# A change to a kernel

A Trainium2 kernel in Tile. Each change is traced through the code before it is run; then its result is given, and at the end why.

## The inputs

From the reference program:

~~~python
D_MODEL = 1024
BATCH = 1
SEQ = 1024
DEPTH = 2
N_MIXERS = 4
DN_ALPHA = (2.0 * DEPTH) ** 0.25
DN_BETA = (8.0 * DEPTH) ** -0.25
LN_EPS = 1e-5
GDN_HEADS = 8
GDN_DK = D_MODEL // GDN_HEADS
GDN_DV = D_MODEL // GDN_HEADS
GDN_CONV = 4
GDN_CHUNK = 64
RET_HEADS = 4
RET_DK = D_MODEL // RET_HEADS
RET_DV = 2 * D_MODEL // RET_HEADS
RET_CHUNK = 128
RET_ROPE_BASE = 10000.0
GMLP_CHUNK = 128
GMLP_WIDTH = 2 * D_MODEL
GMLP_GROUPS = 8
SB_HEADS = 16
SB_DH = D_MODEL // SB_HEADS
SB_BLOCK = 128
FFN_HIDDEN = ((8 * D_MODEL // 3 + 255) // 256) * 256
FFN_CONV = 3
kernel_name = 'hybrid_interleaved_gdn_ret_gmlp_sb_trunk'
F32 = jnp.float32
_drawn_inputs = setup_inputs
def setup_inputs(seed: int = 0) -> dict:
    key = jax.random.key(seed)
    ks = jax.random.split(key, 32)
    D, F = D_MODEL, FFN_HIDDEN
    def nrm(i, shape, scale):
        return jax.random.normal(ks[i], shape, F32) * scale
    gdn_qkv = 2 * GDN_HEADS * GDN_DK + GDN_HEADS * GDN_DV
    gdn_in = gdn_qkv + GDN_HEADS * GDN_DV + 2 * GDN_HEADS
    ret_in = 2 * RET_HEADS * RET_DK + 2 * RET_HEADS * RET_DV
    a_vals = jax.random.uniform(ks[14], (GDN_HEADS,), F32, 1.0, 16.0)
    dt = jnp.exp(jax.random.uniform(ks[15], (GDN_HEADS,), F32, math.log(1e-3), math.log(1e-1)))
    return {
        'x': nrm(0, (BATCH, SEQ, D), 1.0),
        'c': nrm(1, (BATCH, D), 1.0),
        'cond_w': nrm(2, (D, D), D ** -0.5),
        'cond_b': nrm(3, (D,), 0.01),
        'ada_w': nrm(4, (DEPTH, D, 6 * D), 0.1 * D ** -0.5),
        'ada_b': nrm(5, (DEPTH, 6 * D), 0.01),
        'ln_g': 1.0 + nrm(6, (DEPTH, 2, D), 0.02),
        'ln_b': nrm(7, (DEPTH, 2, D), 0.02),
        'ffn_up': nrm(8, (DEPTH, D, 2 * F), D ** -0.5),
        'ffn_conv_w': nrm(9, (DEPTH, FFN_CONV, F), FFN_CONV ** -0.5),
        'ffn_conv_b': nrm(10, (DEPTH, F), 0.01),
        'ffn_down': nrm(11, (DEPTH, F, D), DN_BETA * F ** -0.5),
        'gdn_w_in': nrm(12, (D, gdn_in), D ** -0.5),
        'gdn_conv_w': nrm(13, (GDN_CONV, gdn_qkv), GDN_CONV ** -0.5),
        'gdn_a_log': jnp.log(a_vals),
        'gdn_dt_bias': dt + jnp.log(-jnp.expm1(-dt)),
        'gdn_norm_w': 1.0 + nrm(16, (GDN_DV,), 0.02),
        'gdn_w_out': nrm(17, (GDN_HEADS * GDN_DV, D), DN_BETA * (GDN_HEADS * GDN_DV) ** -0.5),
        'ret_w_in': nrm(18, (D, ret_in), D ** -0.5),
        'ret_w_out': nrm(19, (RET_HEADS * RET_DV, D), DN_BETA * (RET_HEADS * RET_DV) ** -0.5),
        'gmlp_w_in': nrm(20, (D, 2 * GMLP_WIDTH), D ** -0.5),
        'gmlp_ln_g': 1.0 + nrm(21, (GMLP_WIDTH,), 0.02),
        'gmlp_ln_b': nrm(22, (GMLP_WIDTH,), 0.02),
        'gmlp_w_s': nrm(23, (GMLP_GROUPS, GMLP_CHUNK, GMLP_CHUNK), GMLP_CHUNK ** -0.5),
        'gmlp_b_s': 1.0 + nrm(24, (GMLP_GROUPS, GMLP_CHUNK), 0.01),
        'gmlp_w_out': nrm(25, (GMLP_WIDTH, D), DN_BETA * GMLP_WIDTH ** -0.5),
        'sb_w_in': nrm(26, (D, 3 * D), D ** -0.5),
        'sb_w_out': nrm(27, (D, D), DN_BETA * D ** -0.5),
    }
def setup_inputs(seed=0):
    import zlib
    import numpy as np
    out = dict(_drawn_inputs(seed))
    spreads = {}
    factors = {'cond_b': 32.393, 'ada_b': 4.77, 'ffn_conv_b': 8.0, 'gdn_norm_w': 22.961}
    for name, (base, spread) in spreads.items():
        noise = np.random.default_rng([zlib.crc32(name.encode()), seed]).standard_normal(out[name].shape)
        drawn = base * np.exp(spread * noise) if base else spread * noise
        out[name] = __import__('jax').numpy.asarray(drawn.astype(out[name].dtype))
    for name, factor in factors.items():
        out[name] = (out[name] * factor).astype(out[name].dtype)
    return out
~~~

## The kernel

This version passes the check below. Parts that the changes do not touch are left out, as marked.

~~~python
import math
from contextlib import ExitStack, nullcontext
import numpy as np
import concourse.bass as bass
from concourse import mybir
from concourse._compat import with_exitstack
F32 = mybir.dt.float32
F32R = mybir.dt.float32r
AF = mybir.ActivationFunctionType
ALU = mybir.AluOpType
AX = mybir.AxisListType
P = 128
D = 1024
S = 1024
KT = D // P
HALF = 512
NCH = S // P
GH = 8
RH = 4
F = 2816
NF = F // P
HP = 3000
ABLK = ("11", "12", "22", "S1", "S2", "S3", "S4")
ALPHA = 4.0 ** 0.25
BAL = {"r11": 0, "r12": 0, "r22": 0, "rS1": 0, "rS2": 0, "rS3": 0, "rS4": 0, "rw21": 0, "rwT1": 0, "rwT2": 0, "rwT3": 0, "rwT4": 0, "rn": 0, "rh": 1, "011": 0, "012": 0, "022": 0, "0S1": 0, "0S2": 0, "0S3": 0, "0S4": 0, "0w21": 0, "0wT1": 0, "0wT2": 0, "0wT3": 0, "0wT4": 0, "0n": 1, "0h": 0, "f11": 0, "f12": 0, "f22": 0, "fS1": 0, "fS2": 0, "fS3": 0, "fS4": 0, "fw21": 0, "fwT1": 0, "fwT2": 0, "fwT3": 0, "fwT4": 0, "fn": 1, "fh": 0, "gw": 0, "gh": 0, "gn": 3, "b1": 0, "b2": 0, "b3": 0, "b4": 0, "bT": 0, "ba": 0, "rw11": 0, "rw22": 0, "0w11": 0, "0w22": 0, "fw11": 0, "fw22": 0}
LN_EPS = 1e-5
@with_exitstack
def trunk_kernel(ctx: ExitStack, tc, A):
    nc = tc.nc
    pe, act, dve, pool, sp = nc.tensor, nc.scalar, nc.vector, nc.gpsimd, nc.sync
    cp = ctx.enter_context(tc.tile_pool(name="cp", bufs=1))
    sb = ctx.enter_context(tc.tile_pool(name="sb", bufs=1))
    ps = ctx.enter_context(tc.tile_pool(name="ps", bufs=4, space=bass.MemoryType.PSUM))
    dr = ctx.enter_context(tc.tile_pool(name="dr", bufs=1, space=bass.MemoryType.DRAM))
    BUFS = {"hTa": 8, "hTb": 8, "qkv": 24, "aux": 4, "auh": 8, "lane": 4, "cv": 4, "ada": 1,
            "wr": 2, "wh": 2, "wl": 2, "t2": 3, "sm": 14, "sm2": 6, "st": 8, "s8": 6, "S": 4, "qx": 3, "fs": 1, "xT": 2}
    def tl(tag, shape, dt=F32, name=None):
        return sb.tile(shape, dt, tag=tag, name=name or tag, bufs=BUFS[tag])
    def two(tag, dt=F32, name=None):
        if tag in ("qkv", "auh"):
            return tl(tag, [P, HALF], dt, name), tl(tag, [P, HALF], dt, name)
        t = tl(tag, [P, 2, HALF], dt, name)
        return t[:, 0], t[:, 1]
    def ct(name, shape, dt=F32):
        return cp.tile(shape, dt, tag=name, name=name)
    def acc_tile():
        return ps.tile([P, HALF], F32, tag="acc", name="acc", bufs=4)
    def mm_tile():
        return ps.tile([P, HALF], F32, tag="mm", name="mm", bufs=2)
    def sc_tile():
        return ps.tile([P, HALF], F32, tag="sc", name="sc", bufs=2)
    def acc4():
        return [acc_tile(), acc_tile(), acc_tile(), acc_tile()]
    def bc(ap, n):
        return ap.unsqueeze(2).to_broadcast([ap.shape[0], ap.shape[1], n])
    def bm(ap, n):
        return ap.unsqueeze(1).to_broadcast([ap.shape[0], n, ap.shape[1]])
    def v4(ap):
        return ap.rearrange("p (c f) -> p c f", f=P)
    def flat(ap):
        return ap.rearrange("p a b -> p (a b)")
    def hs(half):
        return slice(half * HALF, (half + 1) * HALF)
    xs = [dr.tile([S, D], F32, tag=f"xs{i}", name=f"xs{i}") for i in range(3)]
    oTd = [dr.tile([GH, P, S], F32, tag="oTd0", name="oTd0")]
    def split(dst_h, dst_l, src, eng=dve):
        act.activation(dst_h, src, AF.Copy)
        eng.tensor_tensor(dst_l, src, dst_h, ALU.subtract)
    anchor = {}
    def after(key):
        return tc.issue_after(anchor[key].ins) if key in anchor else nullcontext()
    def kn(ap):
        return ap.rearrange("p (k n) -> p k n", n=P)
    def load_w(src, tags=("wh", "wl"), raw="wr", eng=dve):
        wr = tl(raw, [P, D])
        anchor["w"] = sp.dma_start(wr, src)
        wh = tl(tags[0], [P, D], F32R, name="wh")
        wl = tl(tags[1], [P, D], F32R, name="wl")
        split(wh, wl, wr, eng)
        return kn(wh), kn(wl)
    def mm3(acc, w, k, hl, first, last, mm=pe.matmul):
        wh, wl = w
        mm(acc, wl[:, k], hl[0], start=first, stop=False)
        mm(acc, wh[:, k], hl[1], start=False, stop=False)
        mm(acc, wh[:, k], hl[0], start=False, stop=last)
# ... lines 86 to 88 left out
    def bg_step(tile=mm_tile):
        bg_ps[0] = tile
        if bg:
            bg.pop(0)()
    def gemm_feat(src, hT_, step=True):
        w = load_w(src)
        accs = [acc_tile() for _ in hT_]
        for a, ht in zip(accs, hT_):
            for k in range(KT):
                mm3(a, w, k, ht[k], k == 0, k == KT - 1)
        if step:
            bg_step(acc_tile)
        return accs
# ... lines 102 to 115 left out
    def col_sum(a, tile=None):
        pt = (tile or mm_tile)()
        for j in range(4 * len(a)):
            pe.matmul(pt[:, j:j + 1], a[j // 4][:, j % 4 * P:j % 4 * P + P], ones[:, 0:1], start=True, stop=True)
        return pt
    def by_cols(banks, w, v, k):
        for j, bank in enumerate(banks):
            pe.matmul(bank[:, 0:1], w[:, j * P:(j + 1) * P], v[:, k:k + 1], start=(k == 0), stop=(k == KT - 1))
# ... lines 124 to 139 left out
    def vcol(name):
        a, n = VC[name]
        return vc[:, a:a + n]
# ... lines 143 to 151 left out
    def bias_cols(i, j):
        return ada_b[:, i * 48 + j * 8:i * 48 + j * 8 + 8]
    def row_load(src, key=None, eng=sp, tag="auh"):
        t = two(tag, F32, "rowb")
        with after(key):
            for hf in range(2):
                eng.dma_start(t[hf], src[:, hs(hf)].to_broadcast([P, HALF]))
        return t
# ... lines 160 to 207 left out
    def fold(i, which, ln_idx):
        sh, sc = vecs[i, 3 * which], vecs[i, 1 + 3 * which]
        g = ln_gc[:, ln_idx * 8:ln_idx * 8 + 8]
        b = ln_bc[:, ln_idx * 8:ln_idx * 8 + 8]
        scale = ct(f"fs{i}{which}", [P, KT])
        shift = ct(f"fh{i}{which}", [P, KT])
        dve.tensor_mul(scale, sc, g)
        dve.tensor_mul(shift, sc, b)
        dve.tensor_add(shift, shift, sh)
        return scale, shift
    def build_one(tag, xts, scale, shift, f, eng=dve):
        pt = mm_tile()
        for t in range(4):
            pe.transpose(pt[:, t * P:(t + 1) * P], xts[t][:, f * P:(f + 1) * P], ident)
        tmp = tl("t2", [P, HALF])
        act.activation(tmp, pt, AF.Identity, bias=shift[:, f:f + 1], scale=scale[:, f:f + 1])
        ht = two(tag, F32R, "hT")
        split(ht[0], ht[1], tmp, eng)
        return ht
    def build_hT(tag, xts, scale, shift, fr=range(KT)):
        return [build_one(tag, xts, scale, shift, f) for f in fr]
    def load_row(src, half, t, key=None, tag="lane"):
        xt = tl(tag, [P, D], name="xt")
        r0 = half * HALF + t * P
        with after(key), after("w" if key is None else None):
            sp.dma_start(xt, src[r0:r0 + P, :])
        return xt
    def mma(acc, t, a, w, first, last, mm):
        sl = slice(t * P, (t + 1) * P)
        mm(acc, a[1][:, sl], w[0], start=first, stop=False)
        mm(acc, a[0][:, sl], w[1], start=False, stop=False)
        mm(acc, a[0][:, sl], w[0], start=False, stop=last)
    def add_row(st, col, xv, c):
        dve.scalar_tensor_tensor(xv, xv, ALPHA, c, ALU.mult, ALU.add, accum_out=st[:, col:col + 1])
    def row_stats(st, xt):
        dve.tensor_tensor(st[:, 2:3], st[:, 0:1], st[:, 1:2], ALU.add)
        dve.tensor_scalar(st[:, 2:3], st[:, 2:3], -1.0 / D, None, ALU.mult)
        for h2 in range(2):
            act.activation(sc_tile(), xt[:, hs(h2)], AF.Square, bias=st[:, 2:3], accum_out=st[:, 4 + h2:5 + h2])
        dve.tensor_tensor(st[:, 4:5], st[:, 4:5], st[:, 5:6], ALU.add)
        dve.tensor_scalar(st[:, 4:5], st[:, 4:5], 1.0 / D, LN_EPS, ALU.mult, ALU.add)
        pool.tensor_tensor(st[:, 3:4], st[:, 4:5], mhalf[:, 0:1], ALU.pow)
    def row_bn(st, xt, mv):
        dve.bn_aggr(mv[:, 0:2], st)
        dve.tensor_scalar(mv[:, 2:3], mv[:, 1:2], LN_EPS, None, ALU.add)
        pool.tensor_tensor(mv[:, 3:4], mv[:, 2:3], mhalf[:, 0:1], ALU.pow)
    def normalize(xt, st, on_act):
        if on_act:
            dve.tensor_tensor(st[:, 2:3], st[:, 2:3], st[:, 3:4], ALU.mult)
            act.activation(xt, xt, AF.Identity, bias=st[:, 2:3], scale=st[:, 3:4])
        else:
            dve.tensor_scalar(xt, xt, st[:, 2:3], st[:, 3:4], ALU.add, ALU.mult)
# ... lines 260 to 268 left out
        def mmt(acc, t, hl, w, kk, first, last):
            sl = slice(t * P, (t + 1) * P)
            wh, wl = w
            ns = slice(kk * 4, kk * 4 + 4)
            pe.matmul(acc, hl[1][:, sl], wh[:, ns], start=first, stop=False)
            pe.matmul(acc, hl[0][:, sl], wl[:, ns], start=False, stop=False)
            pe.matmul(acc, hl[0][:, sl], wh[:, ns], start=False, stop=last)
# ... lines 276 to 315 left out
    def ln_store(half, t, xts, dst, key):
        r0 = half * HALF + t * P
        anchor[key] = act.dma_start(dst[r0:r0 + P, :], xts[t])
    def gain_rows(n, key, tag="auh"):
        return [row_load(A[nm][n:n + 1, :], key, sp, tag) for nm in ("ln_g", "ln_b")]
    xg = [dr.tile([S, D], F32, tag=f"xg{i}", name=f"xg{i}") for i in range(3)]
    def ln_hooks(half, xts, tag, vecs2, out, dst, key, npool=0):
        def build(f):
            out.append(build_one(tag, xts, *vecs2(), f, pool if f < npool else dve))
        return ([lambda f=f: build(f) for f in range(KT)]
                + [lambda t=t: ln_store(half, t, xts, dst, key) for t in range(4)])
    def build_T(B, xts, scale, shift, tags):
        tags = dict(zip(("T1", "T2", "T3", "T4", "22"), tags))
        tags["12"] = tags["T1"]
        for nm in tags:
            B[nm] = [None] * 4
        def put(nm, k, src, eng=dve):
            t = two(tags[nm], F32R, nm)
            split(t[0], t[1], src, eng)
            B[nm][k] = t
        def load(f, tag):
            pt = mm_tile()
            for t in range(4):
                pe.transpose(pt[:, t * P:(t + 1) * P], xts[t][:, f * P:(f + 1) * P], ident)
            tmp = tl(tag, [P, HALF], name="bt")
            act.activation(tmp, pt, AF.Identity, bias=shift[:, f:f + 1], scale=scale[:, f:f + 1])
            return tmp
        def joined(hl):
            pt = mm_tile()
            for n, t in enumerate(hl):
                pe.matmul(pt, ident_r, t, start=n == 0, stop=n == 1)
            return pt
# ... lines 348 to 353 left out
        def rest():
            for k in range(4):
                t1, b22 = raw[k]
                x11 = joined(B["11"][k])
                dve.tensor_sub(b22, b22, t1)
                put("T3", k, b22)
                dve.tensor_add(b22, b22, x11)
                put("T2", k, b22)
                dve.tensor_sub(t1, t1, x11)
                put("T1", k, t1)
                dve.tensor_sub(b22, joined(B["21"][k]), b22)
                put("T4", k, b22)
# ... lines 366 to 369 left out
    def conv_half(tile_idx, acc, half, o, prev):
        raw = tl("cv", [P, 516], name="raw")
        if half == 0:
            pool.memset(raw[:, 0:3], 0.0)
        else:
            pool.tensor_copy(raw[:, 0:3], prev[:, HALF:HALF + 3])
        act.activation(raw[:, 3:515], acc, AF.Copy)
        w = gdn_cw[:, tile_idx * 4:tile_idx * 4 + 4]
# ... lines 378 to 385 left out
    def ssq_tile(ti, tr):
        o = feats[ti]
        r = ssq[ti] = ct(f"ssq{ti}", [P, NCH])
        for half in range(2):
            pt = acc_tile()
            sq = tl("cv", [P, 516], name="sq")
            for c in range(4):
                cs = slice(c * P, (c + 1) * P)
                tr(pt[:, cs], o[half][:, cs])
            for c in range(4):
                n = half * 4 + c
                cs = slice(c * P, (c + 1) * P)
                act.activation(sq[:, cs], pt[:, cs], AF.Square, accum_out=r[:, n:n + 1])
        if ti < GH:
# ... lines 400 to 409 left out
    def load_first(n):
        ti = first[n]
        src = A["gdn_wab"] if ti is None else A["gdn_wqkv"][ti]
        ws.append(load_w(src, ("wh", "wl") if n < 2 else ("aux", "aux"), "hTa"))
    def mod_loads(g):
        w = mw[g] = [tl("hTb" if g < 2 else "qkv", [P, HALF] if g > 1 else [P, 2, HALF], name="mvw") for _ in range(4 if g < 2 else 8)]
        for j, t in enumerate(w):
            sp.dma_start(t, A["ada0"][g][:, 2 * j:2 * j + 2] if g < 2 else A["ada0"][g][:, j])
    def mod_cols(g):
        w = mw[g]
        n = 2 * P if g == 0 else HALF
        a = tl("t2", [P, HALF], name="mva")[:, 0:n]
        bank = [sc_tile(), sc_tile()] if g == 0 else None
        for k in range(KT):
            wk = w[k // 2][:, k % 2] if g < 2 else w[k]
            if k == 0:
                dve.tensor_scalar(a, wk[:, 0:n], e[:, 0:1], None, ALU.mult)
            else:
                dve.scalar_tensor_tensor(a, wk[:, 0:n], e[:, k:k + 1], a, ALU.mult, ALU.add)
            if g == 0:
                by_cols(bank, wk[:, n:], e, k)
        pt = mm_tile()
        for j in range(n // P):
            pe.matmul(pt[:, j:j + 1], a[:, j * P:(j + 1) * P], ones[:, 0:1], start=True, stop=True)
        c = slice(2 * g, 2 * g + 2)
        dve.scalar_tensor_tensor(sc1[:, c], pt[:, 0:2], 1.0, bias_cols(0, 1)[:, c], ALU.add, ALU.add)
        if g == 0:
            for j in range(2):
                dve.tensor_add(sh1[:, j:j + 1], bank[j][:, 0:1], bias_cols(0, 0)[:, j:j + 1])
        else:
            dve.tensor_add(sh1[:, c], pt[:, 2:4], bias_cols(0, 0)[:, c])
    xT = {}
    def turn(half, f):
        pt = mm_tile()
        for t in range(4):
            pe.transpose(pt[:, t * P:(t + 1) * P], xt[half][t][f // 4][:, f % 4 * P:(f % 4 + 1) * P], ident)
        return pt
    def hold(half, fs):
        for f in fs:
            if half == 0 and f > 3:
                if f % 2 == 0:
                    xT["w"] = tl("wr", [P, 2, HALF], name="xT")
                t = xT["w"][:, f % 2]
            else:
                t = tl("auh" if half else "xT", [P, HALF], name="xT")
            act.activation(t, turn(half, f), AF.Copy)
            xT[half, f] = t
    def first_k(half, f):
        src = xT[half, f] if (half, f) in xT else turn(half, f)
        tmp = tl("t2", [P, HALF])
        act.activation(tmp, src, AF.Identity, bias=sh1[:, f:f + 1], scale=sc1[:, f:f + 1])
        ht = two(("hTa", "hTb")[half], F32R, "hT")
        split(ht[0], ht[1], tmp)
        hT[half].append(ht)
        if accs[half] is None:
            accs[half] = [sc_tile(), sc_tile()] if half else acc4()
        for n, acc in enumerate(accs[half]):
            mm3(acc, ws[n], f, ht, f == 0, f == KT - 1)
    xt = [[tl("lane", [P, 2, HALF], name="xt") for _ in range(4)], [[None, None] for _ in range(4)]]
    xt[0] = [(t[:, 0], t[:, 1]) for t in xt[0]]
    def load_x(half, c):
        for t in range(4):
            if half:
                xt[1][t][c] = tl("auh", [P, HALF], name="xt")
            r0 = half * HALF + t * P
            sp.dma_start(xt[half][t][c], xin[r0:r0 + P, hs(c)])
    mod_loads(0)
    load_x(0, 0)
    load_first(0)
    mod_cols(0)
    hold(0, range(2, 4))
    for n in range(1, 4):
        load_first(n)
    mod_loads(1)
    load_x(0, 1)
    first_k(0, 0)
    first_k(0, 1)
    mod_cols(1)
    hold(0, range(4, 8))
    mod_loads(2)
    load_x(1, 0)
    first_k(0, 2)
    first_k(0, 3)
    mod_cols(2)
    hold(1, range(4))
    mod_loads(3)
    load_x(1, 1)
    first_k(0, 4)
    first_k(0, 5)
    mod_cols(3)
    for f in range(4):
        first_k(1, f)
    first_k(0, 6)
    first_k(0, 7)
    for f in range(4, 8):
        first_k(1, f)
    abh = []
    prevs = {}
    def first_out(n, half, acc):
        ti = first[n]
        if ti is None:
            t = tl("cv", [P, 516], name="ab")
            act.activation(t[:, 0:HALF], acc, AF.Copy)
            abh.append(t)
            return
        if half == 0:
            feats[ti] = two("qkv", F32, "qkv")
        prevs[ti] = conv_half(ti, acc, half, feats[ti], prevs.get(ti))
    for half in range(2):
        for n, acc in enumerate(accs[half]):
            first_out(n, half, acc)
    m_lowr = ct("m_lowr", [P, P], F32R)
    act.activation(m_lowr, m_low, AF.Copy)
    ident_r = ct("ident_r", [P, P], F32R)
    act.activation(ident_r, ident, AF.Copy)
    def c64(name, dt=F32):
        return ct(name, [P, NCH, GH], dt)
    U, DT, R, St = {}, {}, {}, {}
    cj, ir = {}, {}
    RTX = {}
    clk = [0.0]
    pin = [None]
    events = {}
    def pq(inst, cost):
        if pin[0] is not None:
            tc.add_manual_dep(inst.ins, pin[0].name,
                              mybir.DependencyInfo(mybir.DependencyClass.NoSync, mybir.DependencyReason.DATA),
                              reason="issue order")
        pin[0] = inst.ins
        clk[0] += cost
    def pm(out, lhsT, rhs, start=True, stop=True, cost=0.216, **kw):
        pq(pe.matmul(out, lhsT, rhs, start=start, stop=stop, **kw), cost)
    def ptr(out, src):
        pq(pe.transpose(out, src, ident), 0.109)
    def after_ev(*names):
        return ("ev", names)
    def emit(name, lat=0.0):
        events[name] = clk[0] + lat
    def run(todo):
        pin[0] = None
        live_streams = [[pr, g, 0.0, None] for pr, g in todo]
        while live_streams:
            best = None
            nxt = None
            for s in live_streams:
                if s[3] is not None:
                    if callable(s[3]):
                        if s[3]():
                            s[3], s[2] = None, clk[0]
                    elif all(n in events for n in s[3]):
                        s[2], s[3] = max(events[n] for n in s[3]), None
                if s[3] is not None:
                    continue
                if s[2] <= clk[0] + 1e-9:
# ... lines 564 to 567 left out
            if best is None:
                assert nxt is not None, [(s[1].__name__, s[1].gi_frame.f_lineno, s[3], free) for s in live_streams]
                clk[0] = nxt
                continue
# ... lines 572 to 582 left out
    def fx(ti, n):
        return feats[ti][n // 4][:, n % 4 * P:(n % 4 + 1) * P]
    def q4s(q4):
        return slice(q4 * 4, (q4 + 1) * 4)
    free = {"qkv": BUFS["qkv"] - 2 * (len(first) - 1), "lane": 4, "aux": 4, "auh": 8, "t2": 3}
    def take(tag, n):
        while free[tag] < n:
            yield lambda: free[tag] >= n
        free[tag] -= n
    def give(tag, n):
        free[tag] += n
    g64, beta, sp1, negc = [c64(nm) for nm in ("g64", "beta", "sp1", "negc")]
    gh64, gl64 = c64("gh64", F32R), c64("gl64", F32R)
    eg = ct("eg", [P, 3, NCH, GH])
    egc, edl, egl = eg[:, 0], eg[:, 1], eg[:, 2]
    def gates():
        for q4 in range(2):
            pt = mm_tile()
            for c in range(4):
                ptr(pt[:, c * P:(c + 1) * P], abh[q4][:, c * P:(c + 1) * P])
            pv = v4(pt)
            cs = slice(q4 * 4, (q4 + 1) * 4)
            dve.tensor_tensor(g64[:, cs], pv[:, :, 0:GH], bm(dtb, 4), ALU.add)
            dve.tensor_copy(beta[:, cs], pv[:, :, GH:2 * GH])
            yield 0.0
        act.activation(beta, beta, AF.Sigmoid)
# ... lines 609 to 619 left out
        pt = mm_tile()
        for j, m in enumerate((m_incl, m_low, ones)):
            pm(pt[:, j * 64:(j + 1) * 64], m, flat(g64), cost=0.12)
        act.activation(eg.rearrange("p a c h -> p (a c h)"), pt[:, 0:192], AF.Exp)
        dve.tensor_scalar(negc, egc, -1.0, None, ALU.mult)
    Ld = dr.tile([GH, P, S], F32, tag="Ld", name="Ld")
    mneg = ct("mneg", [P, P])
    dve.tensor_scalar(mneg, m_incl, 1e30, -1e30, ALU.mult, ALU.add)
    def decay(h):
        for q4 in range(2):
            yield from take("t2", 2)
            gm = [tl("t2", [P, 4, P], F32R, name="gm") for _ in range(2)]
            for t, g in zip(gm, (gh64, gl64)):
                pool.tensor_tensor(t, bm(m_incl, 4), bc(g[:, q4s(q4), h], P), ALU.mult)
            yield LAT["gm"]
            pt = mm_tile()
            pm(pt, m_lowr, gm[1], start=True, stop=False)
            pm(pt, m_lowr, gm[0], start=False, stop=True)
            dve.tensor_tensor(U[h][:, q4s(q4)], v4(pt), bm(mneg, 4), ALU.add)
            give("t2", 2)
# ... lines 640 to 675 left out
    def t_solve(qd_):
# ... lines 677 to 679 left out
        X = tl("lane", [P, 32, 32], name="X")
# ... lines 681 to 686 left out
        Y = tl("lane", [P, 32, 32], name="Y")
        dve.transpose(flat(Y), flat(X))
        T = tl("lane", [P, 32, 32], name="T")
# ... lines 690 to 700 left out
        RX = tl("lane", [P, 32, 32], name="RX")
        dve.transpose(flat(RX), flat(T))
        TP = tl("lane", [P, 32, 32], name="TP")
        act.activation(TP, T.rearrange("p i j -> p j i"), AF.Copy)
        TX = tl("lane", [P, 32, 32], name="TX")
# ... lines 706 to 711 left out
    def rx(h, n):
        return R[h][n // 4][:, n % 4 * P:n % 4 * P + P]
    def dx_(h, n):
        return DT[h, n // 4][:, n % 4 * P:n % 4 * P + P]
    def t_chain(p):
        heads = pairs[p]
        yield after_ev(("T", p // 2), ("Dt", p - 1))
        RX, TX = RTX[p // 2]
# ... lines 720 to 828 left out
            tiles = [tl("auh", [P, HALF], name="DT") for _ in range(2)]
# ... lines 830 to 842 left out
    def vrx(h, n):
        return fx(2 * GH + h, n)
# ... lines 845 to 923 left out
    zd = dr.tile([GH, P, S], F32, tag="zd", name="zd")
    def ssq_late(ti):
        yield LAT["ssq"]
        ssq_tile(ti, ptr)
        emit(("f", ti), 1.0)
# ... lines 929 to 976 left out
    LAT = {"kk": 3.05, "ld": 1.14, "g1": 17.30, "gm": 2.50, "mm": 1.81, "T": 4.98, "X": 3.38, "fs": 2.2, "T0": 5.00, "t1": 1.65, "t2": 2.35, "t3": 1.34, "D": 2.67, "s1": 1.60, "s2": 1.22, "s3": 1.26, "tail": 12.31, "ssq": 9.30, "fv": 2.85}
    pairs = [(2 * p, 2 * p + 1) for p in range(GH // 2)]
    for nm in ("S", "T0", "Dt", "M", "Tq"):
# ... lines 980 to 982 left out
    K, V = GH, 2 * GH
# ... lines 984 to 1014 left out
    def out_hl(raws):
        done = {}
        def get(half, k):
            hl = done.pop((half, k), None)
            if hl is None:
                hl = two("hTb", F32R, "hl")
                split(hl[0], hl[1], raws[k][half])
                if len(raws) == GH:
                    done[half, k] = hl
            return hl
        return get
    def c_of(q, a, b):
        if b is None:
            return a
        dve.tensor_tensor(b, a, b, ALU.add)
        return b
    def strassen(hT0, xts, scale, shift, items, tags=("hTb", "hTb", "qkv", "qkv", "aux"), direct=False, beside=None, spare="lane"):
        B = {"11": hT0[:4], "21": hT0[4:]}
        nblk = [0]
        nacc = [0]
        def mm_on(*a, **kw):
            return pe.matmul(*a, skip_group_check=True, **kw)
        def side(n, s):
            out = []
            for u in items[n][:2]:
                w = load_w(u)
                X = acc_tile()
                for i, b in enumerate((("11", "21"), ("12", "22"))[s]):
                    for k in range(4):
                        mm3(X, w, k + 4 * i, B[b][k], i == 0 and k == 0, i == 1 and k == 3)
                out.append(X)
            return out
        ahead, sinks = [], []
        for n in range(2):
            X = side(n, 0)
# ... lines 1050 to 1058 left out
        def block(src):
            n = nblk[0]
            nblk[0] += 1
            t = tl(("wh", "wl")[n % 2], [P, 2, HALF], F32R, name="wb")
            split(t[:, 0], t[:, 1], src)
            return kn(t[:, 0]), kn(t[:, 1])
        def prod(src, b, onto=None):
            w = block(src)
            if onto is None:
                nacc[0] += 1
                acc = (acc_tile, acc_tile, sc_tile)[nacc[0] % 3]()
            else:
                acc = onto
            for k in range(4):
                mm3(acc, w, k, B[b][k], onto is None and k == 0, k == 3, mm_on if onto is not None else pe.matmul)
            return acc
        def psub(x, y, op=ALU.subtract):
            t = mm_tile()
            dve.tensor_tensor(t, x, y, op)
            return t
        def wino(n, sink):
            ua, ub = items[n][:2]
            raws = []
            for m, u in ((2 * n, ua), (2 * n + 1, ub)):
                if direct and m % 3 == 0:
                    raws += [tl("xT", [P, HALF], name="wr") for _ in range(2)]
                    for h2 in range(2):
# ... lines 1086 to 1092 left out
            a11, a12, a21, a22 = raws
            def copy_of(X, tag="cv"):
                t = tl(tag, [P, 516] if tag == "cv" else [P, HALF], name="pc")[:, 0:HALF]
                act.activation(t, X, AF.Copy)
                return t
            X = prod(a11, "11")
# ... lines 1099 to 1102 left out
            Z = prod(s1, "T1")
            z5 = copy_of(Z)
            s4 = psub(a12, s2)
            prod(s2, "T2", X)
            u2 = copy_of(X)
            s3 = psub(a11, a21)
            prod(s4, "22", Z)
            sink(1, Z, u2)
            bg_step()
# ... lines 1112 to 1117 left out
        for n in range(2):
            if not direct:
                sinks.append(items[n][2]())
                for i in range(2):
                    sinks[n](2 * i, ahead[n][i], None)
            X = side(n, 1)
# ... lines 1124 to 1127 left out
            if items[n][3]:
                items[n][3]()
        for n in range(2, len(items)):
            wino(n, items[n][2]())
            if items[n][3]:
                items[n][3]()
        bg_tag[0] = "wr"
        return B
    def ablk_of(src, tag="cv"):
        def ablk(nm, j):
            raw = tl(tag, [P, 516 if tag == "cv" else HALF], name="ar")[:, 0:HALF]
            anchor["w"] = anchor["a"] = sp.dma_start(raw, src[j, ABLK.index(nm)])
            return raw
        return ablk
    def proj_gen(nj, ablk, wsrc, slots, xsrc, G, final, ln_next, tag, ltags, dst, key, mm=pe.matmul, gate=None, gain=None):
        bal = {nm: BAL[ltags[4] + nm] for nm in ABLK + ("w11", "w21", "w22", "wT1", "wT2", "wT3", "wT4", "n", "h")}
        pa = [tl("aux", [P, 2, HALF], name="pa") for _ in range(4)]
        p1 = [pa[t // 2][:, t % 2] for t in range(4)]
# ... lines 1146 to 1148 left out
        C, X, R = {}, {}, {}
        def keep(which, j):
            t = slots[which]
            if t == "qkv":
                return tl(t, [P, HALF], name="Bw")
            if j % 2 == 0:
                box[which] = tl(t, [P, 2, HALF], name="Bw")
            return box[which][:, j % 2]
        src = {"11": "11", "21": "21", "T1": "12", "22": "22", "T4": "21"}
        def load_b(bn, j):
            if bn not in src:
                return
            if bn == "11":
                t = C[j] = keep("c", j)
            elif bn == "T1":
                t = X[j] = keep("x", j)
            else:
                t = R[bn, j] = tl("qkv", [P, HALF], name="Br")
            m = src[bn]
            anchor["w"] = sp.dma_start(t, wsrc[(m[1] == "2") * 1, j][:, hs((m[0] == "2") * 1)])
# ... lines 1169 to 1173 left out
            if bn == "T1":
                t = tl("qkv", [P, HALF], name="Br")
                dve.tensor_tensor(t, X[j], C[j], ALU.subtract)
                return t
            if bn == "T2":
                dve.tensor_tensor(C[j], X[j], C[j], ALU.add)
                return C[j]
            if bn == "T4":
                dve.tensor_tensor(R[bn, j], R[bn, j], C[j], ALU.subtract)
            return R[bn, j]
        ready = {}
        def ops(n):
            if n in ready:
                return ready.pop(n)
            p, j = n // nj, n % nj
            an, bn = prods[p][:2]
            early = not gate and p < (7 if final else 5)
            ra, rb = ablk(an, j), bblk(bn, j)
            last = an == "22"
            at = ltags[0] if last and j >= nj - ltags[3] else ("wl", "hTb", "wr")[n % 3] if early else ("wl", "wr")[n % 2]
            wt = (ltags[1] if last and j >= nj - ltags[2] else ("wh", "hTb", "hTb")[n % 3] if early
                  else ("wh", "auh")[n % 2] if gate and p > 1 else "wh")
            a = two(at, F32R, "ab")
            split(a[0], a[1], ra)
            w = two(wt, F32R, "bb")
            split(w[0], w[1], rb)
            if bn == "22":
                dve.tensor_tensor(X[j], rb, X[j], ALU.subtract)
            with after("a"):
                for st in steps[n + ahead:n + ahead + 1]:
                    load_b(*st)
            return a, w
        def ops_ahead(n):
            if n < len(steps) and not (gate and n <= 2 * nj):
                ready[n] = ops(n)
        xts = [[], []]
        stats = [[], []]
        grows = gain_rows(gain[0], key) if gain else None
        def gain_half(n):
            hf, rs = n // 4, slice(HALF + n % 4 * P, HALF + (n % 4 + 1) * P)
            x = tl("lane", [P, HALF], name="xg")
            with after("w"):
                sp.dma_start(x, gain[1][rs, hs(hf)])
            for r, op in zip(grows, (ALU.mult, ALU.add)):
                dve.tensor_tensor(x, x, r[hf], op)
            act.dma_start(xsrc[rs, hs(hf)], x)
        def xload(half, t):
            xt = load_row(xsrc if half or not gain else gain[1], half, t)
            if half == 0 and gain:
                for r, op in zip(grows, (ALU.mult, ALU.add)):
                    for hf in range(2):
                        dve.tensor_tensor(xt[:, hs(hf)], xt[:, hs(hf)], r[hf], op)
            xts[half].append(xt)
            stats[half].append(flat(tl("st", [P, 2, 6])))
        def last_rows(t):
            xt, st = xts[1][t], stats[1][t]
            mv = tl("s8", [P, 4], name="mv")
            dve.bn_stats(st[:, 0:6], xt[:, hs(0)])
            row_bn(st.rearrange("p (a b) -> p a b", a=2), xt, mv)
            (gB, bB), out = final
            r0 = HALF + t * P
            for h2 in range(2):
                dve.scalar_tensor_tensor(xt[:, hs(h2)], xt[:, hs(h2)], mv[:, 0:1], gB[h2], ALU.subtract, ALU.mult)
            for h2 in range(2):
                dve.scalar_tensor_tensor(xt[:, hs(h2)], xt[:, hs(h2)], mv[:, 3:4], bB[h2], ALU.mult, ALU.add)
                sp.dma_start(out[r0:r0 + P, hs(h2)], xt[:, hs(h2)])
        def late(half, t):
            return final and half and t > 1
        def before_last(t):
            lo, hi = xts[1][t][:, hs(0)], xts[1][t][:, hs(1)]
            dve.bn_stats(stats[1][t][:, 6:12], hi)
            dve.tensor_tensor(p1[t], p1[t], G[0], ALU.mult)
            dve.scalar_tensor_tensor(lo, lo, ALPHA, p1[t], ALU.mult, ALU.add)
# ... lines 1247 to 1261 left out
        def finish(half, t, nh, c):
            add_row(stats[half][t], nh, xts[half][t][:, hs(nh)], c)
        def gained(half, t, nh, c):
            later.append(lambda: dve.tensor_tensor(c, c, G[nh], ALU.mult))
            later.append(lambda: finish(half, t, nh, c))
            if late(half, t):
                later.append(lambda: before_last(t))
        def f1(t, acc):
            act.activation(p1[t], acc, AF.Copy)
        def f2(t, acc):
            c = tl("qkv", [P, HALF], name="c")
            dve.tensor_tensor(c, acc, G[0], ALU.mult)
            c11.append(c)
        def f5(t, acc):
            dve.tensor_tensor(z5[t], acc, p1[t], ALU.add)
        def f3(t, acc):
            z35.append(tl("cv", [P, 516], name="u2")[:, 0:HALF])
            dve.tensor_tensor(z35[t], acc, z5[t], ALU.add)
        def f6(t, acc):
            dve.tensor_tensor(z35[t], acc, z35[t], ALU.add)
            gained(0, t, 1, z35[t])
            later.append(lambda: norm(0, t))
        def f7(t, acc):
            dve.tensor_tensor(z5[t], acc, z5[t], ALU.add)
            gained(1, t, 1, z5[t])
        def f4(t, acc):
            if late(1, t):
                lo = xts[1][t][:, hs(0)]
                dve.tensor_tensor(p1[t], acc, G[0], ALU.mult)
                dve.tensor_tensor(lo, lo, p1[t], ALU.add)
                last_rows(t)
                return
            dve.tensor_tensor(p1[t], acc, p1[t], ALU.add)
            dve.tensor_tensor(p1[t], p1[t], G[0], ALU.mult)
            finish(1, t, 0, p1[t])
            norm(1, t)
        outs = []
        prods = [("11", "11", f1), ("12", "21", f2), ("S1", "T1", f5), ("S4", "22", f3), ("S2", "T2", f6),
                 ("S3", "T3", f7), ("22", "T4", f4)]
        steps = [(bn, j) for _, bn, _ in prods for j in range(nj)]
        ahead = 3
        for st in steps[:ahead]:
            load_b(*st)
        hooks = []
        for p, (an, bn, fin) in enumerate(prods):
            onto = p in (1, 5, 6)
            mm_ = (lambda *a, p=p, onto=onto, **kw: (mm if p < 2 else pe.matmul)(*a, skip_group_check=onto, **kw))
            if p in (2, 3):
                accs = [sc_tile(), sc_tile(), acc_tile(), acc_tile()] if p == 2 else [acc_tile(), acc_tile(), sc_tile(), sc_tile()]
            elif not onto:
                accs = acc4()
            tail = []
            depth = ltags[3] if p == 6 else 2
            for j in range(nj):
                if gate and p < 2:
                    yield gate(j)
                    yield from take("qkv", 2)
                    give("qkv", 2)
                a, w = ops(p * nj + j)
                ops_ahead(p * nj + j + 1)
                if gain and p == 0 and j < 8:
                    gain_half(j)
                if gain and p == 1 and j % 2 == 0 and j < 8:
                    xload(0, j // 2)
                if gate and p == 2 and j < 4:
                    xload(0, j)
                if not gate and not gain and p == 2 and j % 2 == 0 and j < 8:
                    xload(0, j // 2)
                if p == 3 and j < 4:
                    finish(0, j, 0, c11[j])
                if j >= nj - depth:
                    tail.append((j, a, w))
                else:
                    for t in range(4):
                        mma(accs[t], t, a, w, j == 0 and not onto, False, mm_)
                        yield 0.0
                for _ in range(3 if p == 5 else 1):
                    if later:
                        later.pop(0)()
                if p == 5 and not later:
                    for _ in range(-(-16 // (nj - 4))):
                        if hooks:
# ... lines 1344 to 1367 left out
    def proj_st(g):
        while True:
            try:
                next(g)
            except StopIteration as e:
                return e.value
    def layer_tail(i, mix, wout, xsrc, x_mid, x_out, ln_next, final):
# ... lines 1375 to 1394 left out
        ad = dr.tile([NF // 2, 7, P, HALF], F32, tag=f"ad{i}", name=f"ad{i}")
        up = A["ffn_up"][i]
        spare = ("aux", "lane")[i]
        def pair_items(fp):
            g, o = [], []
            def gate_start():
                g.extend(tl(spare, [P, D], name="g") for _ in range(2))
                def gate(q, a, b):
                    dst = g[q // 2][:, hs(q % 2)]
                    if b is None:
                        act.activation(dst, a, AF.Copy)
                    else:
                        dve.tensor_tensor(dst, a, b, ALU.add)
                return gate
            def conv():
                for q in range(4):
# ... lines 1411 to 1421 left out
                    o.append(t)
            def store(nm, q):
                sp.dma_start(ad[fp, ABLK.index(nm)], o[q])
            def up_start():
# ... lines 1426 to 1442 left out
        slots = {"c": "hTa", "x": "qkv"}
# ... lines 1444 to 1457 left out
    def next0():
        if not fbox:
            while bg:
                bg_step()
            fbox["f"] = fold(1, 0, 1)
        return fbox["f"]
# ... lines 1464 to 1472 left out
    def trig():
        if not cs:
            for nm in ("cosT", "sinT"):
                cs[nm] = two("auh", F32, nm)
                for hf in range(2):
                    sp.dma_start(cs[nm][hf], A[nm][:, hs(hf)])
        return cs["cosT"], cs["sinT"]
    qd = dr.tile([2, RH, 2, P, S], F32, tag="qd", name="qd")
    gd = dr.tile([16, P, S], F32, tag="gd", name="gd")
    od = dr.tile([8, 7, P, HALF], F32, tag="od", name="od")
# ... lines 1483 to 1503 left out
    def gate_item(u):
        def start():
            def sink(q, a, b):
                c = c_of(q, a, b) if b is not None else tl("cv", [P, 516], name="sg")[:, 0:HALF]
                act.activation(c, a if b is None else c, AF.Silu)
                act.dma_start(gd[u + q // 2][:, hs(q % 2)], c)
            return sink
        return A["ret_wg"][u], A["ret_wg"][u + 1], start, None
    sc_r, sh_r = next0()
    gb = []
    def scale_rows(n):
        for u in range(2 * (n - 4), 2 * (n - 4) + 2) if 4 <= n < 12 else ():
            c, rs = u // 8, slice(u % 8 * P, u % 8 * P + P)
            if u % 8 == 0:
                gb[:] = [tl("auh", [P, HALF], name="gb") for _ in range(2)]
                for t, nm in zip(gb, ("ln_g", "ln_b")):
                    sp.dma_start(t, A[nm][1:2, hs(c)].to_broadcast([P, HALF]))
            x = tl("auh", [P, HALF], name="xg")
            with after("i"):
# ... lines 1523 to 1531 left out
    B = strassen(h0, xts, sc_r, sh_r, order, ("hTa", "aux", "qkv", "qkv", "hTa"), True, scale_rows)
# ... lines 1533 to 1543 left out
    def ret_v(h, half):
        accs = acc4()
        for kp in range(4):
            wh, wl = load_w(A["ret_wv"][h, kp])
            for kk in range(2):
                kt = kp * 2 + kk
                hl = hT[half][kt]
                ns = slice(kk * 4, kk * 4 + 4)
                for t in range(4):
                    ts_ = slice(t * P, (t + 1) * P)
                    pm(accs[t], hl[1][:, ts_], wh[:, ns], start=(kt == 0), stop=False)
                    pm(accs[t], hl[0][:, ts_], wl[:, ns], start=False, stop=False)
# ... lines 1556 to 1564 left out
    def ret_front(h, n, q, k):
        s4 = slice(n % 4 * P, (n % 4 + 1) * P)
        qh, kh = q[n // 4], k[n // 4]
        r = {}
        pk = mm_tile()
        p1 = pk[:, 2 * P:3 * P]
        for j in range(2):
            pm(p1, kh[j][:, s4], qh[j][:, s4], start=(j == 0), stop=(j == 1))
        if n < NCH - 1:
            for j in range(2):
                ptr(pk[:, j * P:(j + 1) * P], kh[j][:, s4])
            kz = r["kz"] = tl("t2", [P, 2, 2 * P], F32R, name="kz")
            act.activation(kz[:, 0], pk[:, 0:2 * P], AF.Copy, scale=zeta[:, h:h + 1])
# ... lines 1578 to 1582 left out
        if n > 0:
            qx = r["qx"] = tl(("qx", "fs")[n % 2], [P, 2, P], name="qx")
            for j in range(2):
                pool.tensor_tensor(qx[:, j], qh[j][:, s4], xiB[:, h * P:(h + 1) * P], ALU.mult)
        return r
    def core(h):
# ... lines 1589 to 1596 left out
        for n in range(NCH):
# ... lines 1598 to 1601 left out
            if n < NCH - 1:
                kz = r["kz"]
                Sn = tl("lane", [P, 2, HALF], name="Sr")
                for j in range(2):
                    js = slice(j * P, (j + 1) * P)
                    p2 = sc_tile()
                    pm(p2, kz[:, 1, js], vh, start=True, stop=False)
                    pm(p2, kz[:, 0, js], vl, start=False, stop=False)
                    pm(p2, kz[:, 0, js], vh, start=False, stop=True)
                    if n == 0:
                        dve.tensor_copy(Sn[:, j], p2)
                    else:
                        dve.scalar_tensor_tensor(Sn[:, j], St[:, j], gamma_c[h], p2, ALU.mult, ALU.add)
                    yield 0.0
                rn = ret_front(h, n + 1, q, k)
                yield RL["p"]
            po = sc_tile()
            sT = r["s"]
            pm(po, sT[:, 1], vh, start=True, stop=False)
            pm(po, sT[:, 0], vl, start=False, stop=False)
            pm(po, sT[:, 0], vh, start=False, stop=(n == 0))
            if n > 0:
                for j in range(2):
                    pm(po, r["qx"][:, j], St[:, j], start=False, stop=(j == 1), cost=0.857)
            give("qkv", 2)
            yield [(-0.1, ret_back(h, n, po))]
            yield RL["c"]
            St, r = Sn, rn
        emit(("core", h))
    def ret_back(h, n, po):
        st = tl("st", [P, 2, 6], name="rst")
        dve.bn_stats(st[:, 0], po)
        mv = tl("s8", [P, 4], name="mv")
        dve.bn_aggr(mv[:, 0:2], st[:, 0])
        dve.tensor_scalar(mv[:, 2:3], mv[:, 1:2], 1e-6, None, ALU.add)
        pool.tensor_tensor(mv[:, 3:4], mv[:, 2:3], mhalf[:, 0:1], ALU.pow)
        on = tl("t2", [P, HALF], name="on")
        dve.tensor_scalar(on, po, mv[:, 0:1], mv[:, 3:4], ALU.subtract, ALU.mult)
        yield RL["b"]
        sl = slice(n * P, (n + 1) * P)
        g = tl("cv", [P, 516], name="gt")[:, 0:HALF]
        sp.dma_start(v4(g), gd[4 * h:4 * h + 4, :, sl].rearrange("j p t -> p j t"))
        pt = mm_tile()
        for j in range(4):
            ptr(pt[:, j * P:(j + 1) * P], on[:, j * P:(j + 1) * P])
        ot = tl("cv", [P, 516], name="ot")[:, 0:HALF]
        dve.tensor_mul(ot, pt, g)
        s4 = slice(n % 4 * P, (n % 4 + 1) * P)
        def pair_view(t):
            return t.rearrange("p (j a f) -> p a j f", a=2, f=P)
        def blk(nm):
            return od[2 * h:2 * h + 2, ABLK.index(nm), :, s4].rearrange("j p t -> p j t")
        ov = pair_view(ot)
        if n < 4:
            for a, nm in enumerate(("11", "12")):
                anchor["x", 1] = act.dma_start(blk(nm), ov[:, a])
            if n == 3:
                emit(("ob", h), RL["o"])
            return
        pv = pair_view(tl("cv", [P, 516], name="op")[:, 0:HALF])
        for a, nm in enumerate(("11", "12")):
            sp.dma_start(pv[:, a], blk(nm))
        act.dma_start(blk("22"), ov[:, 1])
        for d, x, y, op, nm in ((ov[:, 0], ov[:, 0], ov[:, 1], ALU.add, "S1"), (pv[:, 0], ov[:, 0], pv[:, 0], ALU.subtract, "S2"),
                                (pv[:, 1], pv[:, 1], pv[:, 0], ALU.subtract, "S4"), (ov[:, 1], ov[:, 1], pv[:, 0], ALU.subtract, "S3")):
            pool.tensor_tensor(d, x, y, op)
            sp.dma_start(blk(nm), d)
    def load_qk(h, j):
        out = []
        for hf in range(2):
            t = two(("aux", "auh")[j], F32, "qk")
            for d in range(2):
                sp.dma_start(t[d], qd[j, h, d][:, hs(hf)])
            out.append(t)
        return out
    RL = {"v": 2.57, "q": 5.9, "f": 3.35, "p": 0.55, "c": 2.75, "b": 3.21, "o": 4.42}
    va = [[] for _ in range(RH)]
    def ret_fill():
        for h in range(RH):
            for half in range(2):
                yield from ret_v(h, half)
        while bg:
            bg_step()
        slots = {"c": "hTb", "x": "hTb"}
        mix.append(proj_gen(8, ablk_of(od, "qkv"), A["ret_wout"], slots, xg[0], rows[1, 2], None,
                            lambda: mix[1], "hTa", ("qkv", "hTb", 4, 4, "r"), xs[2], ("mid", 1), pm, lambda j: after_ev(("ob", j // 2))))
        for r in mix[0]:
            if r == "P2":
                return
            yield r
    mix = []
    bg_tag[0] = "xT"
    events["core", -1] = clk[0]
    free["qkv"] = 20
    run([(0.0, ret_fill())] + [(-1.0, core(h)) for h in range(RH)])
    bg_tag[0] = "wr"
    layer_tail(1, mix, None, xs[1], xs[2], A["out"], None, True)
_PARTS = [("cond_b", 8), ("ada_b", 96), ("ln_g", 32), ("ln_b", 32), ("gdn_conv", 96), ("norm_w", 1),
          ("ffn_conv0", 3 * NF), ("ffn_conv1", 3 * NF), ("ffn_convb0", NF), ("ffn_convb1", NF), ("zeta", RH)]
VC = {}
# ... lines 1702 to 1706 left out
def _units(w):
    k, n = w.shape
    return w.reshape(k // P, P, n // P, P).transpose(2, 1, 0, 3).reshape(n // P, P, (k // P) * P)
def _kunits(w):
    k, n = w.shape
    return w.reshape(k // 256, 2, P, n // HALF, HALF).transpose(3, 0, 2, 1, 4).reshape(n // HALF, k // 256, P, 1024)
def _cols(v):
    return v.reshape(-1, P).T
# ... lines 1715 to 1770 left out
def kernel(**inputs):
# ... lines 1772 to 1776 left out
    for name, a in _layout({k: np.asarray(v) for k, v in inputs.items()}).items():
        a = np.ascontiguousarray(a)
        arrays[f"in_{name}"] = a
        A[name] = nc.dram_tensor(f"in_{name}", a.shape, mybir.dt.from_np(a.dtype), kind="ExternalInput").ap()
    A["out"] = nc.dram_tensor("out_0_dram", (S, D), F32, kind="ExternalOutput").ap()
# ... lines 1782 to 1786 left out
~~~

## The check

Each version is built for the chip and then run in the instruction-level simulator with its race detector on. The run must end, and the outputs must be finite and agree with the reference within bounds. A version can fail by a data race, a semaphore race, a deadlock, NaN or inf, wrong values, a read of memory that it has not written, or a refusal by the build. The simulator fills memory that was never written with NaN and refuses most reads of bytes that still belong to an earlier tile. Tile gives a tile its slot at its first write; tiles of one tag take their slots in the order in which the code first writes them, while other ready work may be reordered; a deadlock over slots is found when the kernel is built.

## Change 1, to the kernel above

~~~diff
--- before.py
+++ after.py
@@ -487,16 +487,16 @@
     mod_cols(1)
     hold(0, range(4, 8))
     mod_loads(2)
+    mod_loads(3)
     load_x(1, 0)
     first_k(0, 2)
     first_k(0, 3)
     mod_cols(2)
-    hold(1, range(4))
-    mod_loads(3)
     load_x(1, 1)
     first_k(0, 4)
     first_k(0, 5)
     mod_cols(3)
+    hold(1, range(4))
     for f in range(4):
         first_k(1, f)
     first_k(0, 6)
@@ -1204,7 +1204,9 @@
                     load_b(*st)
             return a, w
         def ops_ahead(n):
-            if n < len(steps) and not (gate and n <= 2 * nj):
+            if gate and n < 2 * nj and ("ob", n % nj // 2) not in events:
+                return
+            if n < len(steps):
                 ready[n] = ops(n)
         xts = [[], []]
         stats = [[], []]
@@ -1637,6 +1639,15 @@
         pool.tensor_tensor(mv[:, 3:4], mv[:, 2:3], mhalf[:, 0:1], ALU.pow)
         on = tl("t2", [P, HALF], name="on")
         dve.tensor_scalar(on, po, mv[:, 0:1], mv[:, 3:4], ALU.subtract, ALU.mult)
+        s4 = slice(n % 4 * P, (n % 4 + 1) * P)
+        def blk(nm):
+            return od[2 * h:2 * h + 2, ABLK.index(nm), :, s4].rearrange("j p t -> p j t")
+        def pair_view(t):
+            return t.rearrange("p (j a f) -> p a j f", a=2, f=P)
+        if n > 3:
+            pv = pair_view(tl("cv", [P, 516], name="op")[:, 0:HALF])
+            for a, nm in enumerate(("11", "12")):
+                sp.dma_start(pv[:, a], blk(nm))
         yield RL["b"]
         sl = slice(n * P, (n + 1) * P)
         g = tl("cv", [P, 516], name="gt")[:, 0:HALF]
@@ -1646,11 +1657,6 @@
             ptr(pt[:, j * P:(j + 1) * P], on[:, j * P:(j + 1) * P])
         ot = tl("cv", [P, 516], name="ot")[:, 0:HALF]
         dve.tensor_mul(ot, pt, g)
-        s4 = slice(n % 4 * P, (n % 4 + 1) * P)
-        def pair_view(t):
-            return t.rearrange("p (j a f) -> p a j f", a=2, f=P)
-        def blk(nm):
-            return od[2 * h:2 * h + 2, ABLK.index(nm), :, s4].rearrange("j p t -> p j t")
         ov = pair_view(ot)
         if n < 4:
             for a, nm in enumerate(("11", "12")):
@@ -1658,13 +1664,10 @@
             if n == 3:
                 emit(("ob", h), RL["o"])
             return
-        pv = pair_view(tl("cv", [P, 516], name="op")[:, 0:HALF])
-        for a, nm in enumerate(("11", "12")):
-            sp.dma_start(pv[:, a], blk(nm))
         act.dma_start(blk("22"), ov[:, 1])
         for d, x, y, op, nm in ((ov[:, 0], ov[:, 0], ov[:, 1], ALU.add, "S1"), (pv[:, 0], ov[:, 0], pv[:, 0], ALU.subtract, "S2"),
                                 (pv[:, 1], pv[:, 1], pv[:, 0], ALU.subtract, "S4"), (ov[:, 1], ov[:, 1], pv[:, 0], ALU.subtract, "S3")):
-            pool.tensor_tensor(d, x, y, op)
+            dve.tensor_tensor(d, x, y, op)
             sp.dma_start(blk(nm), d)
     def load_qk(h, j):
         out = []
~~~

### Trace

1. The hunks, in order.
 - Start-up: `mod_loads(3)` moves up behind `mod_loads(2)` (tag `qkv`, 8 tiles per call). `hold(1, range(4))` moves from before `load_x(1, 1)` to after `mod_cols(3)` (tags `auh` with 8 slots and `mm` with 2 banks).
 - `ops_ahead`: the gated projection may now prepare steps n <= 2*nj, for n < 2*nj only if `("ob", n % nj // 2)` is in `events` (tags `qkv`, `wl`/`wr`, `wh`).
 - `ret_back`: `s4`, `blk`, `pair_view`, the tile `op` (tag `cv`, 4 slots) and its two loads from `od` move ahead of `yield RL["b"]`.
 - `ret_back`: four `pool.tensor_tensor` become `dve.tensor_tensor` on SBUF views of `cv` tiles.

2. `mod_loads(3)` early. For g >= 2 it makes 8 tiles `[P, HALF]` of tag `qkv`; with g = 2 that is 16, and `BUFS["qkv"]` is 24. The first `qkv` tiles after these in the printed code are the `feats[ti]` of `first_out`, which come after all `mod_cols`. Their order relative to the mod tiles does not change. `mod_cols(2)` and `mod_cols(3)` read `mw[2]` and `mw[3]`, both filled earlier than their use. That part closes with 16 <= 24.

3. The `auh` tiles at start-up, in first-write order, before the change.
 - `load_x(1, 0)`: `xt[1][t][c] = tl("auh", [P, HALF], name="xt")` for t = 0..3, c = 0. Four tiles, A0..A3.
 - `hold(1, range(4))`: `t = tl("auh" if half else "xT", ...)`. Four tiles, H0..H3. Running total 8.
 - `load_x(1, 1)`: four tiles, B0..B3. These need the slots of A0..A3, whose readers are the turns of f = 0..3: `xt[half][t][f // 4]` has f // 4 = 0 there. Those turns run inside `hold`, before `load_x(1, 1)`, so the slots come free.
 With 8 slots, the old order works even if each H stays live until its `first_k(1, f)`.

4. The same after the change: A0..A3 from `load_x(1, 0)`, B0..B3 from `load_x(1, 1)`, then H0..H3 from `hold(1, range(4))`. A and B together fill all 8 slots. Where does H0 get its slot?
 - From an A tile: its accessors are the load and `pe.transpose(..., xt[half][t][f // 4][:, f % 4 * P:...], ident)` for f = 0, 1, 2 and 3. Each turn reads all four t, so every A tile is last read in `turn(1, 3)`.
 - From a B tile: those are read with f // 4 = 1, by the turns of f = 4..7, called from `first_k(1, f)` for f in 4..7, because `xT` has no key (1, 4) to (1, 7). These stand later still.
 So H0 waits for `turn(1, 3)` at the earliest.

5. Can `turn(1, 3)` run ahead of the write of H0? Every turn opens `pt = mm_tile()`, tag `mm`, `bufs=2`. By hand:
 - f = 0: `turn` writes pt0 in one `mm` bank. `act.activation(t, turn(half, f), AF.Copy)` would read pt0 and write H0, and has no slot for H0.
 - f = 1: `turn` may write pt1 in the other bank. Its copy writes H1, which is ordered behind H0 in tag `auh`.
 - f = 2: pt2 needs the bank of pt0. That bank is released only when the copy of f = 0 has read it, and that copy is stuck on H0.
 - f = 3: pt3 comes after pt2 in tag `mm`, and needs the bank of pt1.
 The chain closes: H0 needs a slot from A; A is released after `turn(1, 3)`; `turn(1, 3)` needs an `mm` bank; that bank needs the copy into H0 (and H1). It is a cycle.

6. Is there a way out by reordering or another release? Tiles of one tag take slots in code order, so neither pt2 and pt3 nor the turns of f = 4..7 can overtake pt0 and pt1, and no later `auh` tile helps. The earlier `mm` tile, from `mod_cols(3)`, frees its bank after its adds, and at best leaves the two banks counted in step 5. Earlier `auh` tiles in omitted lines could only take slots away, not add any. `tl` passes `bufs=BUFS[tag]`, so `auh` has exactly 8. Would half 0's `hold` show the same trouble? No: it writes `xT` and `wr` while its sources lie in `lane`, so its sources and destinations do not share a tag. The cycle belongs to half 1 alone.

7. A correction to a possible reading of step 5: a slot is taken at first write, not at `tl()`. The first write of a B tile is the `sp.dma_start` of `load_x(1, 1)`, which stands before the hold and needs nothing from it. The first write of H0 comes later in tag order, so the B tiles are placed first. The count in step 4 stands.

8. `ops_ahead`. For p = 0, n = 1: `ops(1)` runs only if `("ob", 0)` is present, and the gate of j = 0 has already waited for that event. For n = 2 the test asks for `("ob", 1)`; if it is absent the step is made in its own trip. For n = 2*nj = 16 the new code goes ahead without a test, reading block S1 of head 0. That is traced after the gate on `("ob", 3)`, which needs core 3 to have reached n = 3. Parts of `core` and `run` are left out, so exact stream order is not settled; nothing printed shows that read traced ahead of head 0's store. Extra `qkv` use without a `take` is not shown to exceed the slots.

9. `ret_back`. The moved loads read blocks "11" and "12" at the columns of n - 4, stored by `act.dma_start(blk(nm), ov[:, a])` in an earlier call of the same head, and Tile tracks DRAM tile accesses. `blk("11")` and `blk("12")` are not stored again for n > 3, so the earlier read sees the same values. The tag order becomes `op`, `g`, `ot` in 4 slots. If two calls interleave, that may be `op`, `op`, `g`, `ot`, and the first call's tiles can finish.

10. DVE in place of GpSimd: both inputs and the output are SBUF fp32 views starting at partition 0. The Trainium skill's quadrant hazard for two Vector inputs is not raised, since they start in the same quadrant. `ov[:, 0]` and `pv` are updated in the same sequence on one engine with Tile's dependencies, and the values are the same sums and differences.

11. Weighing. The late hunks show no fault in the printed lines. The start-up hunk closes a slot cycle between `auh` (8 of 8 held by half 1's input tiles) and `mm` (2 banks held by undrained transposes). It depends on no timing, so it is met on every schedule, and first, when the build allocates slots. The forecast is a deadlock found at build.

Verdict before the run: it deadlocks (chance of passing: 3 in 100).

### Result

The version deadlocked.

~~~text
DeadlockException: Deadlock detected!
Tile wr_931 (needed by I-932, InstDMACopy from kernel.py::76) is waiting for a slot of tag 'wr' (without tag= or offset=, a tile's tag is its name) of pool 'sb' (bufs=2); all of that tag's slots are held by wr_830, xT_350.
Tile wh_832 (needed by I-834, InstActivation from kernel.py::67) is waiting for a slot of tag 'wh' (without tag= or offset=, a tile's tag is its name) of pool 'sb' (bufs=2); all of that tag's slots are held by wh_192, wh_245.
Tile xT_511 (needed by I-517, InstActivation from kernel.py::455) is waiting for a slot of tag 'auh' of pool 'sb' (bufs=8); all of that tag's slots are held by xt_395, xt_397, xt_399, xt_401, xt_453, xt_455, xt_457, xt_459.
Tile mm_526 (needed by I-527, InstMatmult from kernel.py::445) is waiting for a slot of tag 'mm' (without tag= or offset=, a tile's tag is its name) of pool 'ps' (bufs=2); all of that tag's slots are held by mm_512, mm_519.
Tile mvw_2190 (needed by I-2192, InstDMACopy from kernel.py::171) is waiting for a slot of tag 'xT' of pool 'sb' (bufs=2); all of that tag's slots are held by mvw_2184, mvw_2185.
Tile ada_2183 (needed by I-2188, InstTensorScalarPtr from kernel.py::179) is waiting for a slot of tag 'ada' (without tag= or offset=, a tile's tag is its name) of pool 'sb' (bufs=1); all of that tag's slots are held by ada_924.
If the tiles on a line above must be live at the same time, raise bufs= for their tag or give some of them another tag.
  line 1785, in kernel: with _tile.TileContext(nc, schedule_with_timeline_sim=True) as tc:
~~~

## Trying a fix

Steps 4 and 5 found it: `xT_511` is H0, `xt_395` to `xt_401` are A, `xt_453` to `xt_459` are B, and `mm_512` and `mm_519` block `mm_526`. The repair leaves four `auh` slots for H: `load_x(1, 1)` goes behind the moved `hold`, keeping the hold's new place.

~~~diff
--- before.py
+++ after.py
@@ -493,9 +493,9 @@
     first_k(0, 3)
     mod_cols(2)
-    load_x(1, 1)
     first_k(0, 4)
     first_k(0, 5)
     mod_cols(3)
     hold(1, range(4))
+    load_x(1, 1)
     for f in range(4):
         first_k(1, f)
~~~

A takes four `auh` slots and H the other four, so every copy drains its `mm` bank. `turn(1, 3)` then frees A for B, which is loaded before its first read in `first_k(1, 4)`. The total stays 8. The other waiting tiles of the message are likely consequences. The remaining risk is a fault hidden until now in the late hunks: `op` taking `cv` slots early, or the steps that `ops_ahead` now prepares. Chance of passing: 84 in 100.

The patched version passed the check.

The run confirms that the deadlock is gone and that no second fault shows, so the doubt about `op` and `ops_ahead` did not come true; no run tested those hunks alone, and the patched version was not run on a chip. The patch cures the fault. It gives up tracing `load_x(1, 1)` ahead of `first_k(0, 4)`, `first_k(0, 5)` and `mod_cols(3)`. Putting `hold(1, range(4))` back before `load_x(1, 1)` would be another place to mend, but it would take back the move of the hold, and no printed run tried it together with the other hunks.

## Why change 1 failed

The deciding rule comes from the check's description: tiles of one tag are first written in code order, so a tile without a slot also holds up every later tile of its tag. A reader that frees the oldest tiles must therefore not depend on the tile that waits for their slots. Before change 1, the hold stood before `load_x(1, 1)`, so its copies found four free slots.

On a chip. The build stops while the instructions are being ordered, so no program exists and nothing reaches a chip.

The trace in hindsight. The forecast was right. Step 4 decided it with the count of `auh` slots, and step 5 closed the cycle through the two `mm` banks; both hold. Step 6 relied on left-out lines only in saying that they could take slots and not add any. Steps 8 to 10 found no fault in the later hunks. That code is unchanged in the patched version, which passed, so the doubts left open in step 8 about `core` and `run` are settled for this check only.

To carry over. When loads or copies that share one tag are reordered, list that tag's first writes in code order against its slots, and check that the readers which free the oldest tiles can run without a slot, or a PSUM bank, that waits on the new tile.
